# Two-layer adaLN block: bidirectional SSD, then windowed attention, each with MoE

A Trainium2 kernel in raw Bass, and a series of changes to it. Each change is traced through the code, then its result is given.

The kernel runs five engine programs, one for each of sync, gpsimd, ScalarE, TensorE and VectorE, and orders them only by counting semaphores. The sync program loads constants and inputs and then streams weight units through a ring of six SBUF slots, waiting for an old unit's count before it reuses its slot. In the first layer TensorE projects 24 chunks, ScalarE copies each into a padded buffer `pre`, a five-tap convolution follows, and the chunks feed a state-space scan in both directions. `tmp`, `ssb` and `big` are overlaid with many views whose lifetimes follow one another. The second layer is windowed attention with a sink, and each layer ends in a mixture of experts.

## The inputs

The reference program's inputs, by name, type and shape:

~~~text
x: float32 [1, 256, 1024]
c: float32 [1, 1024]
ctx: float32 [1, 256, 1024]
c_ctx: float32 [1024]
ada_w: float32 [2, 1024, 6144]
ada_b: float32 [2, 6144]
norm1_w: float32 [2, 1024]
norm2_w: float32 [2, 1024]
ssd_in_w: float32 [1, 1024, 5184]
ssd_conv_w: float32 [1, 5, 3072]
ssd_conv_b: float32 [1, 3072]
ssd_dt_bias: float32 [1, 2, 32]
ssd_a_log: float32 [1, 2, 32]
ssd_d: float32 [1, 32]
ssd_norm_w: float32 [1, 2048]
ssd_out_w: float32 [1, 2048, 1024]
attn_qkv_w: float32 [1, 1024, 1536]
attn_sink: float32 [1, 16]
attn_out_w: float32 [1, 1024, 1024]
router_w: float32 [1024, 16]
router_bias: float32 [16]
moe_w_gate: float32 [2, 16, 1024, 512]
moe_w_up: float32 [2, 16, 1024, 512]
moe_w_down: float32 [2, 16, 512, 1024]
shared_w_gate: float32 [2, 1024, 512]
shared_w_up: float32 [2, 1024, 512]
shared_w_down: float32 [2, 512, 1024]
final_norm_w: float32 [1024]
~~~

## The kernel

This version passes the check below. Parts that the changes do not touch are left out, as marked.

~~~python
from contextlib import ExitStack
import numpy as np
import concourse.bass as bass
from concourse import mybir
F32 = mybir.dt.float32
BF16 = mybir.dt.bfloat16
ALU = mybir.AluOpType
ACT = mybir.ActivationFunctionType
AX = mybir.AxisListType
P = 128
D = 1024
KD = D // P
S = 256
T = 2 * S
NT = T // P
EPS = 1e-6
DI = 2048
KI = DI // P
NH = 32
HP = 64
NG = 4
HG = NH // NG
GW = HG * HP
NCONV = (DI + 2 * NG * P) // P
TAPS = 5
PADS = (TAPS - 1) // 2
SEG = S + 2 * PADS
QH = 16
KVH = 4
HD = 64
SCALE = HD ** -0.5
WINDOW = 128
GRID_W = 64
NE = 16
FE = 512
KF = FE // P
NEG = -1e30
SLOTS = 6
SLOT = 2048
UC = 256
ADA_U = 6 * D // UC
XBC0 = DI
TILE_ORDER = [2, 3, 0, 1]
def host_constants():
    import ml_dtypes
    k = np.arange(P)
    ident = np.eye(P, dtype=np.float32)
    tri_f = (k[:, None] <= k[None, :]).astype(np.float32)
    tri_b = (k[:, None] >= k[None, :]).astype(np.float32)
    rope_m = np.zeros((P, P), np.float32)
    pairs = HD // 4
    for m in range(P):
        base, half = m - (m % (2 * pairs)), (m // pairs) % 2
        p = m % pairs
        if half == 0:
            rope_m[base + pairs + p, m] = -1.0
        else:
            rope_m[base + p, m] = 1.0
    tok = np.arange(S)
    pos = np.stack([tok // GRID_W, tok % GRID_W], axis=0).astype(np.float32)
    inv = (np.float32(10000.0) ** (-np.arange(pairs, dtype=np.float32) / np.float32(pairs))).astype(np.float32)
    axis = (k % HD) // (2 * pairs)
    ang = (pos[axis] * inv[k % pairs][:, None]).astype(np.float32)
    c32 = np.concatenate([ident, tri_f, tri_b, rope_m, np.cos(ang), np.sin(ang)], axis=1).astype(np.float32)
    mask_f = np.where(k[None, :] >= k[:, None], 0.0, NEG)
    mask_b = np.where(k[None, :] <= k[:, None], 0.0, NEG)
    am = []
    for b in range(S // P):
        diff = np.abs(np.arange(S)[None, :] - (b * P + k)[:, None])
        am += [np.where(diff <= WINDOW, 0.0, NEG), np.zeros((P, S))]
    c16 = np.concatenate([ident, mask_f, mask_b] + am, axis=1).astype(ml_dtypes.bfloat16)
    erev = np.tile(np.concatenate([np.arange(NE, 0, -1), np.arange(4, 0, -1)]).astype(np.float32), (P, 1))
    return c32, c16, erev
class Unit:
    def __init__(self, index, parts, arrived):
        self.index, self.parts, self.slot, self.arrived = index, parts, index % SLOTS, arrived
def plan_units(kinds):
    counts = [0] * SLOTS
    units, index = {}, 0
    for name, n, parts in kinds:
        units[name] = []
        for _ in range(n):
            counts[index % SLOTS] += 16 * parts
            units[name].append(Unit(index, parts, counts[index % SLOTS]))
            index += 1
    return units
def build(nc, a, out):
    units = plan_units([("ada0", ADA_U, 1), ("xbc", NCONV // 2, 1), ("ada1", ADA_U, 1), ("z", DI // UC, 1),
                        ("out", KD, 1), ("moe0", (NE + 1) * 6, 1), ("q", 4, 1), ("k", 1, 1), ("v", 1, 1),
                        ("ao", D // UC, 1), ("moe1", (NE + 1) * 6, 1)])
    order = [(n, v) for n in ("ada0", "xbc", "ada1", "z", "out") for v in range(len(units[n]))]
    order1 = [(n, v) for n in ("q", "k", "v", "ao") for v in range(len(units[n]))]
    with ExitStack() as ctx:
        def sb(name, shape, dt=F32):
            return ctx.enter_context(nc.sbuf_tensor(name, shape, dt))
        def sem(name):
            return ctx.enter_context(nc.semaphore(name))
        ring = sb("ring", [P, SLOTS, SLOT])
        hT = sb("hT", [P, KD, T])
        aT = sb("aT", [P, KD, T])
        big = sb("big", [P, 8192])
        ssb = sb("ssb", [P, 10240])
        tmp = sb("tmp", [P, 8192])
        c32 = sb("c32", [P, 4 * P + 2 * S])
        c16 = sb("c16", [P, 3 * P + 2 * T], BF16)
        erev = sb("erev", [P, NE + 4])
        ones = sb("ones", [P, P])
        mean = sb("mean", [P, P])
        par = sb("par", [P, 312])
        cs = sb("cs", [P, 2, KD])
        mod = sb("mod", [P, 2, 48, 2])
        amod = sb("amod", [P, 2, 2, KD, 2])
        rstd = sb("rstd", [P, T])
        rw = sb("rw", [P, KD, NE])
        rb = sb("rb", [P, NE])
        sink = sb("sink", [P, QH])
        comb = sb("comb", [P, NT, NE])
        dtb = sb("dtb", [P, 64])
        expa = sb("expa", [P, 64])
        dskip = sb("dskip", [P, NH])
        dt = sb("dt", [P, NT, 64])
        cum = sb("cum", [P, NT, 64])
        ncum = sb("ncum", [P, NT, 64])
        ecum = sb("ecum", [P, NT, 64])
        wdt = sb("wdt", [P, NT, 64])
        cdec = sb("cdec", [P, NT, 64])
        cumT = sb("cumT", [64, T])
        small = sb("small", [P, 16])
        ps = ctx.enter_context(nc.psum_tensor("ps", [P, 8, 512], F32))
        ident, tri_f, tri_b = c32[:, 0:P], c32[:, P:2 * P], c32[:, 2 * P:3 * P]
        rope_m, cosT, sinT = c32[:, 3 * P:4 * P], c32[:, 4 * P:4 * P + S], c32[:, 4 * P + S:4 * P + 2 * S]
        identb = c16[:, 0:P]
        dmask = [c16[:, P:2 * P], c16[:, 2 * P:3 * P]]
        amask = [c16[:, 3 * P + b * T:3 * P + (b + 1) * T] for b in range(2)]
        xtok = big[:, 0:4096].rearrange("p (t n) -> p t n", t=NT)
        xs = big[:, :].rearrange("p (t n) -> p t n", t=NT)
        BT = ssb[:, 0:2048].rearrange("p (g n) -> p g n", g=NG)
        CT = ssb[:, 2048:4096].rearrange("p (g n) -> p g n", g=NG)
        BK = ssb[:, 4096:6144].rearrange("p (t n) -> p t n", t=NT)
        E = ssb[:, 6144:10240].rearrange("p (b h i) -> p b h i", b=2, h=16)
        wdtw = ssb[:, 6144:6656].rearrange("p (k n) -> p k n", k=KD)
        sp = [ssb[:, 6656 + 256 * n:6912 + 256 * n] for n in range(8)]
        packs = tmp[:, 0:384].rearrange("p (i n) -> p i n", i=3)
        pre = [tmp[:, 520 * n:520 * n + 520].rearrange("p (s n) -> p s n", s=2) for n in range(3)]
        cacc = [tmp[:, 1560 + 512 * n:2072 + 512 * n] for n in range(2)]
        xsT = [tmp[:, 2584 + 512 * n:3096 + 512 * n] for n in range(2)]
        dtx = [[tmp[:, 1024 * b + 512 * d:1024 * b + 512 * d + 512] for d in range(2)] for b in range(2)]
        wx = [tmp[:, 2048 + 512 * n:2560 + 512 * n] for n in range(2)]
        H = [[tmp[:, 3072 + 512 * (3 * d + n):3584 + 512 * (3 * d + n)] for n in range(3)] for d in range(2)]
        yb = [tmp[:, 6144 + 512 * n:6656 + 512 * n] for n in range(2)]
        cbs = [tmp[:, 7168 + 512 * n:7680 + 512 * n] for n in range(2)]
        yT = ssb[:, 0:8192].rearrange("p (k n) -> p k n", k=KI)
        junk = ssb[:, 8192:10240]
        sz = [tmp[:, 512 * n:512 * n + 512] for n in range(2)]
        acc = big[:, 0:4096].rearrange("p (t n) -> p t n", t=NT)
        hid = big[:, 4096:6144].rearrange("p (k n) -> p k n", k=KF)
        sg = [big[:, 6144 + 512 * n:6656 + 512 * n] for n in range(2)]
        rt = [tmp[:, 64 * n:64 * n + 64] for n in range(16)]
        QT = big[:, 0:2048].rearrange("p (c n) -> p c n", c=8)
        KT = big[:, 2048:3072].rearrange("p (c n) -> p c n", c=2)
        V = big[:, 3072:4096].rearrange("p (t n) -> p t n", t=NT)
        O = big[:, 4096:6144].rearrange("p (b n) -> p b n", b=2)
        oT = big[:, 6144:8192].rearrange("p (k n) -> p k n", k=8)
        rq = [ssb[:, 512 * n:512 * n + 512] for n in range(2)]
        pr = [ssb[:, 1024 + 512 * n:1536 + 512 * n] for n in range(2)]
        prT = [ssb[:, 2048 + 512 * n:2560 + 512 * n] for n in range(2)]
        KX = ssb[:, 5120:6144].rearrange("p (c n) -> p c n", c=2)
        rmx = ssb[:, 3072:3104]
        mxa = ssb[:, 3104:3136]
        nmx = ssb[:, 3136:3168]
        den = ssb[:, 3168:3200]
        esk = ssb[:, 3200:3232]
        rden = ssb[:, 3232:3264]
        fnw = ssb[:, 4096:5120]
        fin = ssb[:, 6144:8192].rearrange("p (t n) -> p t n", t=2)
        fsq = ssb[:, 8192:9216]
        n_consts, n_packs, n_x, n_bc = 3, 9, 2, 5
        s_const, s_pack, s_x, s_bc = sem("consts_in"), sem("packs_in"), sem("x_in"), sem("rows_in")
        s_set = sem("memsets")
        s_w = [sem(f"unit_in{n}") for n in range(SLOTS)]
        s_pkT, s_par, s_cs = sem("packs_turned"), sem("params_ready"), sem("silu_c")
        s_xT, s_hd, s_ha = sem("x_turned"), sem("hT_by_dve"), sem("hT_by_act")
        s_ada, s_mod = sem("ada_units"), sem("mod_ready")
        s_sq, s_ms, s_rv, s_rs, s_nx, s_a = (sem("squares"), sem("mean_square"), sem("recip_ms"), sem("rstd_ready"),
# ... lines 185 to 213 left out
        NOUT = [2 * NT, NT]
        TOK = [T, S]
        GU0 = [0, (NE + 1) * KF]
        Y0 = [0, (NE + 1) * NOUT[0]]
        def unit_free(name, v):
            return {"ada0": (s_ada, v + 1), "ada1": (s_ada, ADA_U + v + 1), "xbc": (s_ip, 2 * (v + 1)),
                    "z": (s_z, 2 * (v + 1)), "out": (s_op, v + 1), "q": (s_q, v + 1), "k": (s_kv, 1),
                    "v": (s_kv, 3), "ao": (s_ao, 2 * (v + 1))}[name]
        def expert_free(l, n, j):
            e = (NE + 1) * l + n
            if j in (0, 2):
                return s_gf, 2 * e + 1 + j // 2
            if j in (1, 3):
                return s_gu, GU0[l] + KF * n + j + 1
            if j == 4:
                return s_y4, e + 1
            return s_yn4, Y0[l] + NOUT[l] * (n + 1)
        def cols(w, c0, width):
            return w[:, c0:c0 + width].rearrange("(k p) n -> p k n", p=P)
        def unit_source(name, v):
            if name in ("ada0", "ada1"):
                return cols(a["ada_w"][int(name[3])], v * UC, UC)
            if name == "xbc":
                c0 = XBC0 + DI + v * UC if v < 4 else XBC0 + (v - 4) * UC
                return cols(a["ssd_in_w"][0], c0, UC)
            if name == "z":
                return cols(a["ssd_in_w"][0], v * UC, UC)
            if name == "out":
                return cols(a["ssd_out_w"][0], v * P, P)
            if name == "q":
                return cols(a["attn_qkv_w"][0], v * UC, UC)
            if name == "k":
                return cols(a["attn_qkv_w"][0], QH * HD, UC)
            if name == "v":
                return cols(a["attn_qkv_w"][0], QH * HD + KVH * HD, UC)
            if name == "ao":
                return cols(a["attn_out_w"][0], v * UC, UC)
        def slot(u, k=KD):
            return ring[:, u.slot, :].rearrange("p (k n) -> p k n", k=k)
        def arrived(eng, u, n=0):
            eng.wait_ge(s_w[u.slot], u.arrived + n * 16)
        block = ctx.enter_context(nc.Block())
        @block.sync
        def _(sp_):
            sp_.dma_start(c32[:, :], a["c32"]).then_inc(s_const, 16)
            sp_.dma_start(c16[:, :], a["c16"]).then_inc(s_const, 16)
            sp_.dma_start(erev[:, :], a["erev"]).then_inc(s_const, 16)
            packed = [(0, 0, a["ssd_conv_w"][0].rearrange("t (c p) -> (t c) p", p=P)),
                      (0, 120, a["final_norm_w"].rearrange("(c p) -> c p", p=P)),
                      (1, 0, a["ada_b"].rearrange("l (c p) -> (l c) p", p=P)),
                      (1, 96, a["norm1_w"].rearrange("l (c p) -> (l c) p", p=P)),
                      (1, 112, a["norm2_w"].rearrange("l (c p) -> (l c) p", p=P)),
                      (2, 0, a["ssd_norm_w"].rearrange("l (c p) -> (l c) p", p=P)),
                      (2, 16, a["ssd_conv_b"].rearrange("l (c p) -> (l c) p", p=P)),
                      (2, 40, a["c"].rearrange("l (c p) -> (l c) p", p=P)),
                      (2, 48, a["c_ctx"].rearrange("(c p) -> c p", p=P))]
            for i, r, src in packed:
                sp_.dma_start(packs[r:r + src.shape[0], i, :], src).then_inc(s_pack, 16)
            sp_.dma_start(xtok[:, 0:2, :], a["x"][0].rearrange("(t p) n -> p t n", p=P)).then_inc(s_x, 16)
            sp_.dma_start(xtok[:, 2:4, :], a["ctx"][0].rearrange("(t p) n -> p t n", p=P)).then_inc(s_x, 16)
            events = []
            def load(name, v):
                u = units[name][v]
                if u.index >= SLOTS:
                    s, n = events[u.index - SLOTS]
                    sp_.wait_ge(s, n)
                sp_.dma_start(slot(u, KI if name == "out" else KD), unit_source(name, v)).then_inc(s_w[u.slot], 16)
                events.append(unit_free(name, v))
            def expert_units(l, n, gate, up, down):
                for j in range(6):
                    u = units[f"moe{l}"][j]
                    if not isinstance(n, int):
                        s, c = expert_free(l, n - 1, j)
                        sp_.wait_ge(s, c)
                    else:
                        s, c = events[u.index - SLOTS]
                        sp_.wait_ge(s, c)
                    h = j // 2
                    if j < 4:
                        src = (gate, up)[j % 2][:, h * UC:(h + 1) * UC].rearrange("(k p) n -> p k n", p=P)
                        dst = slot(u)
                    else:
                        src = down[(j - 4) * 2 * P:(j - 3) * 2 * P, :].rearrange("(k p) n -> p k n", p=P)
                        dst = slot(u, 2)
                    sp_.dma_start(dst, src).then_inc(s_w[u.slot], 16)
            def moe(l):
                expert_units(l, 0, a["shared_w_gate"][l], a["shared_w_up"][l], a["shared_w_down"][l])
                with sp_.Fori(0, NE) as e:
                    one = bass.ds(e, 1)
                    expert_units(l, e + 1, a["moe_w_gate"][l, one].rearrange("o k n -> (o k) n"),
                                 a["moe_w_up"][l, one].rearrange("o k n -> (o k) n"),
                                 a["moe_w_down"][l, one].rearrange("o k n -> (o k) n"))
                for n in range(NE + 1):
                    events.extend(expert_free(l, n, j) for j in range(6))
            for name, v in order:
                load(name, v)
            moe(0)
            for name, v in order1:
                load(name, v)
            moe(1)
            for t in range(2):
                sp_.wait_ge(s_fo, t + 1)
                sp_.dma_start(out[0, t * P:(t + 1) * P, :], fin[:, t, :]).then_inc(s_fin, 16)
            sp_.wait_ge(s_fin, 32)
        @block.gpsimd
        def _(pool):
            pool.memset(ones[:, :], 1.0).then_inc(s_set, 1)
            pool.memset(mean[:, :], 1.0 / D).then_inc(s_set, 1)
            pool.wait_ge(s_pkT, 1)
            for n in range(3):
                pool.memset(pre[n][:, :, 0:PADS], 0.0).then_inc(s_set, 1)
                pool.memset(pre[n][:, :, PADS + S:SEG], 0.0).then_inc(s_set, 1)
            def heads(v, col):
                return v[:, col:col + HG].unsqueeze(2).to_broadcast([P, HG, HP])
            def per_head(v):
                return v.rearrange("p (h n) -> p h n", h=HG)
            pool.wait_ge(s_trev, 20)
            pool.wait_ge(s_wdt, 1)
            for g in range(NG):
                cg = slice(g * GW, (g + 1) * GW)
                for q, (d, t) in enumerate([(0, 2), (1, 3), (0, 3), (1, 2), (0, 0), (1, 1)]):
                    n = 6 * g + q
                    if n >= 2:
                        pool.wait_ge(s_b4, 7 * ((n - 2) // 6) + (n - 2) % 6 + 2)
                    pool.tensor_tensor(per_head(wx[n % 2]), per_head(xs[:, t, cg]), heads(wdt[:, t, :], d * NH + g * HG),
                                       ALU.mult).then_inc(s_wx, 1)
                for i, t in enumerate(TILE_ORDER):
                    s = 4 * g + i
                    if s >= 2:
                        pool.wait_ge(s_Y, s - 1)
                    for d in range(2):
                        pool.tensor_tensor(per_head(dtx[s % 2][d]), per_head(xs[:, t, cg]),
                                           heads(dt[:, t, :], d * NH + g * HG), ALU.mult).then_inc(s_dtx, 1)
                    pool.wait_ge(s_dtx, 2 * s + 2)
                    pool.tensor_tensor(per_head(xs[:, t, cg]), per_head(xs[:, t, cg]), heads(dskip[:, :], g * HG),
                                       ALU.mult).then_inc(s_pl, 1)
                    pool.wait_ge(s_pl, s + 1)
                    pool.wait_ge(s_yo, s + 1)
                    pool.tensor_tensor(xs[:, t, cg], xs[:, t, cg], yb[s % 2], ALU.add).then_inc(s_y, 1)
        @block.scalar
        def _(act):
            act.dma_start(wdtw, a["ssd_in_w"][0][:, DI + NCONV * P:DI + NCONV * P + 64].rearrange("(k p) n -> p k n", p=P))\
                .then_inc(s_bc, 16)
            act.dma_start(rw[:, :, :], a["router_w"].rearrange("(k p) n -> p k n", p=P)).then_inc(s_bc, 16)
            rows = [(dtb[:, :], a["ssd_dt_bias"].rearrange("l d h -> (l d h)")),
                    (expa[:, :], a["ssd_a_log"].rearrange("l d h -> (l d h)")),
                    (dskip[:, :], a["ssd_d"].rearrange("l h -> (l h)")),
                    (rb[:, :], a["router_bias"]), (sink[:, :], a["attn_sink"].rearrange("l h -> (l h)"))]
            for dst, src in rows:
                act.dma_start(dst, src.partition_broadcast(P)).then_inc(s_bc, 16)
            act.wait_ge(s_par, 1)
            act.activation(cs[:, :, :], par[:, 296:312].rearrange("p (c k) -> p c k", c=2), ACT.Silu).then_inc(s_cs, 1)
            for k in range(1, KD, 2):
                act.wait_ge(s_xT, k + 1)
                act.copy(hT[:, k, :], ps[:, (k + 1) % 8, :]).then_inc(s_ha, 1)
            def norm_modulate(l, m, n, ready):
                i = 2 * l + m
                for k in range(KD):
                    ready(k)
                    act.activation(aT[:, k, 0:n], hT[:, k, 0:n], ACT.Square).then_inc(s_sq, 1)
                act.wait_ge(s_rv, i + 1)
                act.activation(rstd[:, 0:n], rstd[:, 0:n], ACT.Sqrt).then_inc(s_rs, 1)
                if i == 0:
                    act.wait_ge(s_mod, 3)
                elif l == 1 and m == 0:
                    act.wait_ge(s_mod, 6)
                for k in range(KD):
                    act.wait_ge(s_nx, KD * i + k + 1)
                    for q in range(n // S):
                        ins = act.activation(aT[:, k, q * S:(q + 1) * S], aT[:, k, q * S:(q + 1) * S], ACT.Identity,
                                             bias=mod[:, l, 24 * m + k, q:q + 1], scale=amod[:, l, m, k, q:q + 1])
                    ins.then_inc(s_a, 1)
            def ready0(k):
                if k % 2:
                    act.wait_ge(s_ha, k // 2 + 1)
                else:
                    act.wait_ge(s_hd, k // 2 + 1)
            norm_modulate(0, 0, T, ready0)
            act.wait_ge(s_sp, 2)
            act.activation(sp[1], sp[1], ACT.Exp, scale=-1.0).then_inc(s_spe, 1)
            act.wait_ge(s_bc, 16 * 7)
            act.activation(expa[:, :], expa[:, :], ACT.Exp).then_inc(s_spe, 1)
            def decays():
                act.wait_ge(s_cumv, 4)
                act.activation(ecum[:, :, :], cum[:, :, :], ACT.Exp).then_inc(s_exps, 1)
                act.activation(cdec[:, :, :], cdec[:, :, :], ACT.Exp).then_inc(s_exps, 1)
                act.activation(wdt[:, :, :], wdt[:, :, :], ACT.Exp).then_inc(s_exps, 1)
            def conv_in(i):
                act.wait_ge(s_ip, i + 1)
                if i >= 3:
                    act.wait_ge(s_conv, i - 2)
                else:
                    act.wait_ge(s_set, 8)
                act.copy(pre[i % 3][:, :, PADS:PADS + S], ps[:, i % 3, :].rearrange("p (s n) -> p s n", s=2))\
                    .then_inc(s_pre, 1)
            def conv_silu(i):
                act.wait_ge(s_conv, i + 1)
                if i < 4:
                    dst = BT[:, i, :]
                elif i < 8:
                    dst = CT[:, i - 4, :]
                else:
                    dst = xsT[i % 2]
                    if i >= 10:
                        act.wait_ge(s_tr, i - 5)
                act.activation(dst, cacc[i % 2], ACT.Silu).then_inc(s_sil, 1)
            def tokens(i):
                if 4 <= i < 8:
                    return
                j = i if i < 4 else i - 4
                act.wait_ge(s_tr, j + 1)
                src = ps[:, 3 + j % 2, :].rearrange("p (t n) -> p t n", t=NT)
                dst = BK[:, :, i * P:(i + 1) * P] if i < 4 else xs[:, :, (i - 8) * P:(i - 7) * P]
                act.copy(dst, src).then_inc(s_trev, 1)
            for i in range(NCONV + 3):
                if i < NCONV:
                    conv_in(i)
                if 0 <= i - 1 < NCONV:
                    conv_silu(i - 1)
                if 0 <= i - 3 < NCONV:
                    tokens(i - 3)
            decays()
            for s in range(4 * NG):
                g, t = s // 4, TILE_ORDER[s % 4]
                if s >= 2:
                    act.wait_ge(s_Y, s - 1)
                for q in range(4):
                    act.wait_ge(s_R, 4 * s + q + 1)
                    for j in range(4):
                        h = 4 * q + j
                        col = (h // HG) * NH + g * HG + h % HG
                        ins = act.activation(E[:, s % 2, h, :], ps[:, q, j * P:(j + 1) * P], ACT.Exp,
                                             bias=ncum[:, t, col:col + 1])
                    ins.then_inc(s_E, 1)
# ... lines 448 to 463 left out
                def expert(e):
                    for f in range(KF):
                        q = KF * e + f
                        act.wait_ge(s_gu, GU0[l] + q + 1)
                        if not (isinstance(e, int) and q < 2):
                            act.wait_ge(s_hid, GU0[l] + q - 1)
                        act.activation(sg[f % 2][:, 0:n], ps[:, 2 * (f % 2), 0:n], ACT.Silu).then_inc(s_sg, 1)
# ... lines 471 to 490 left out
            def probs(n):
                act.wait_ge(s_mx, 3 * n + 3)
                if n >= 2:
                    act.wait_ge(s_pt, n - 1)
                act.activation(pr[n % 2], ps[:, n % 2, :], ACT.Exp, bias=nmx[:, n:n + 1], scale=SCALE,
                               accum_out=den[:, n:n + 1]).then_inc(s_p, 1)
            def turned(n):
                act.wait_ge(s_pt, n + 1)
                if n >= 2:
                    act.wait_ge(s_pv, n - 1)
                act.copy(prT[n % 2], ps[:, 2 + n % 2, :]).then_inc(s_ptv, 1)
# ... lines 502 to 519 left out
        def _(pe):
            pe.wait_ge(s_const, 16 * n_consts)
            pe.wait_ge(s_pack, 16 * n_packs)
            for i, rows in enumerate((P, P, 56)):
                ins = pe.transpose(ps[:, 0, i * P:i * P + rows], packs[0:rows, i, :], ident[0:rows, 0:rows])
            ins.then_inc(s_pkT, 1)
            pe.wait_ge(s_x, 32)
            for k in range(KD):
                if k == 7:
                    pe.wait_ge(s_par, 1)
                for t in range(NT):
                    ins = pe.transpose(ps[:, (k + 1) % 8, t * P:(t + 1) * P], xtok[:, t, k * P:(k + 1) * P], ident)
                ins.then_inc(s_xT, 1)
            def ada(l, bank):
                for v, u in enumerate(units[f"ada{l}"]):
                    arrived(pe, u)
                    w = slot(u)
                    for c in range(2):
                        j = 2 * (2 * v + c)
                        for k in range(KD):
                            ins = pe.matmul(ps[:, bank, j:j + 2], w[:, k, c * P:(c + 1) * P], cs[:, :, k],
                                            start=(k == 0), stop=(k == KD - 1))
                    ins.then_inc(s_ada, 1)
            def mean_square(i, n, bank):
                for k in range(KD):
                    pe.wait_ge(s_sq, KD * i + k + 1)
                    ins = pe.matmul(ps[:, bank, 0:n], mean[:, :], aT[:, k, 0:n], start=(k == 0), stop=(k == KD - 1))
                ins.then_inc(s_ms, 1)
            pe.wait_ge(s_set, 2)
            pe.wait_ge(s_hd, 4)
            pe.wait_ge(s_ha, 4)
# ... lines 551 to 560 left out
            def turn_chunk(i):
                if 4 <= i < 8:
                    return
                j = i if i < 4 else i - 4
                pe.wait_ge(s_sil, i + 1)
                if j >= 2:
                    pe.wait_ge(s_trev, j - 1)
                src = BT[:, i, :] if i < 4 else xsT[i % 2]
                for t in range(NT):
                    ins = pe.transpose(ps[:, 3 + j % 2, t * P:(t + 1) * P], src[:, t * P:(t + 1) * P], ident)
                ins.then_inc(s_tr, 1)
            for i in range(NCONV + 2):
# ... lines 573 to 593 left out
                if i == 10:
                    pe.wait_ge(s_cumv, 1)
                    for t in range(NT):
                        ins = pe.transpose(ps[0:64, 5, t * P:(t + 1) * P], cum[:, t, :], ident)
                    ins.then_inc(s_cT, 1)
            pe.wait_ge(s_pre, NCONV)
            ada(1, 0)
            def cb(g):
                if g:
                    pe.wait_ge(s_b4v, 7 * g)
                else:
                    pe.wait_ge(s_trev, 20)
                for t in range(NT):
                    ins = pe.matmul(ps[:, 4, t * P:(t + 1) * P], BT[:, g, t * P:(t + 1) * P],
                                    CT[:, g, t * P:(t + 1) * P], start=True, stop=True)
                ins.then_inc(s_b4, 1)
            def states(g):
                for q, (d, t) in enumerate([(0, 2), (1, 3), (0, 3), (1, 2), (0, 0), (1, 1)]):
                    pe.wait_ge(s_b4v, 7 * g + q + 1)
                    pe.wait_ge(s_wx, 6 * g + q + 1)
                    pe.matmul(ps[:, 4, :], BK[:, t, g * P:(g + 1) * P], wx[q % 2], start=True, stop=True).then_inc(s_b4, 1)
            def cum_rows(s):
                g, t = s // 4, TILE_ORDER[s % 4]
                for q in range(4):
                    if s:
                        pe.wait_ge(s_E, 4 * (s - 1) + q + 1)
                    d = q // 2
                    bank = ps[:, q, :].rearrange("p (h i) -> p h i", h=4)
                    pe.matmul(bank, identb, dmask[d].unsqueeze(1).to_broadcast([P, 4, P]), start=True, stop=False,
                              skip_group_check=True)
                    for j in range(4):
                        h = 4 * q + j
                        col = d * NH + g * HG + h % HG
                        ins = pe.matmul(bank[:, j, :], ident[0:64, col:col + 1].to_broadcast([64, P]),
                                        cumT[:, t * P:(t + 1) * P], start=False, stop=(j == 3), skip_group_check=True)
                    ins.then_inc(s_R, 1)
            def y_off(s):
                g, t = s // 4, TILE_ORDER[s % 4]
                if s:
                    pe.wait_ge(s_yo, s)
                pe.wait_ge(s_b4v, 7 * g + 7)
                lhs = CT[:, g, t * P:(t + 1) * P]
                if t != 2:
                    ins = pe.matmul(ps[:, 6, :], lhs, H[0][{3: 0, 0: 1, 1: 2}[t]], start=True, stop=True)
                if t != 3:
                    ins = pe.matmul(ps[:, 7, :], lhs, H[1][{2: 0, 1: 1, 0: 2}[t]], start=True, stop=True)
                ins.then_inc(s_off, 1)
            def y_diag(s):
                pe.wait_ge(s_dtx, 2 * s + 2)
                pe.wait_ge(s_M, 2 * s + 2)
                for h in range(HG):
                    for d in range(2):
                        ins = pe.matmul(ps[:, 5, h * HP:(h + 1) * HP], E[:, s % 2, d * HG + h, :],
                                        dtx[s % 2][d][:, h * HP:(h + 1) * HP], start=(d == 0), stop=(d == 1))
                ins.then_inc(s_Y, 1)
            pe.wait_ge(s_mod, 4)
            pe.wait_ge(s_cTv, 1)
            pe.wait_ge(s_exps, 3)
            cb(0)
            states(0)
            cum_rows(0)
            for s in range(4 * NG):
                if s + 1 < 4 * NG:
                    cum_rows(s + 1)
                y_off(s)
                y_diag(s)
                if s % 4 == 3 and s // 4 + 1 < NG:
                    cb(s // 4 + 1)
                    states(s // 4 + 1)
            pe.wait_ge(s_E, 16 * NG)
            for b in range(16):
                u = units["z"][b // 2]
                arrived(pe, u)
                if b >= 4:
                    pe.wait_ge(s_sz, b - 3)
                w = slot(u)
                for i in range(2):
                    t = 2 * (b % 2) + i
                    for k in range(KD):
                        ins = pe.matmul(ps[:, b % 4, i * UC:(i + 1) * UC], aT[:, k, t * P:(t + 1) * P], w[:, k, :],
                                        start=(k == 0), stop=(k == KD - 1))
                ins.then_inc(s_z, 1)
            pe.wait_ge(s_yn, NT)
            for k in range(KI):
                if k >= 4:
                    if k % 2:
                        pe.wait_ge(s_yta, (k - 4) // 2 + 1)
                    else:
                        pe.wait_ge(s_ytd, (k - 4) // 2 + 1)
                for t in range(NT):
                    ins = pe.transpose(ps[:, 4 + k % 4, t * P:(t + 1) * P], xs[:, t, k * P:(k + 1) * P], ident)
                ins.then_inc(s_yt, 1)
            pe.wait_ge(s_sz, 16)
            for m in range(KD):
                u = units["out"][m]
                arrived(pe, u)
                if m >= 4:
# ... lines 691 to 700 left out
            def moe_pe(l):
# ... lines 702 to 751 left out
                for k in range(KD):
                    for t in range(nt):
                        ins = pe.transpose(ps[:, k, t * P:(t + 1) * P], acc[:, t, k * P:(k + 1) * P], ident)
                    ins.then_inc(s_mt, 1)
            pe.wait_ge(s_ytd, 8)
# ... lines 757 to 796 left out
            def scores(n):
                b, h = divmod(n, QH)
                kv = h // 4
                lo = slice((h % 2) * HD, (h % 2 + 1) * HD)
                keys = KT if kv % 2 == h % 2 else KX
                if n >= 2:
                    pe.wait_ge(s_p, n - 1)
                pe.matmul(ps[:, n % 2, :], identb, amask[b], start=True, stop=False)
                pe.matmul(ps[:, n % 2, :], QT[lo, h // 2, b * P:(b + 1) * P], keys[lo, kv // 2, :], start=False, stop=True)\
                    .then_inc(s_sc, 1)
            def turn_probs(n):
                pe.wait_ge(s_p, n + 1)
                if n >= 2:
                    pe.wait_ge(s_ptv, n - 1)
                for j in range(NT):
                    ins = pe.transpose(ps[:, 2 + n % 2, j * P:(j + 1) * P], pr[n % 2][:, j * P:(j + 1) * P], ident)
                ins.then_inc(s_pt, 1)
            def pv(n):
                b, h = divmod(n, QH)
                kv = h // 4
                pe.wait_ge(s_ptv, n + 1)
                for j in range(NT):
                    ins = pe.matmul(ps[:, 4 + 2 * b + h // 8, (h % 8) * HD:(h % 8 + 1) * HD], prT[n % 2][:, j * P:(j + 1) * P],
                                    V[:, j, kv * HD:(kv + 1) * HD], start=(j == 0), stop=(j == NT - 1))
                ins.then_inc(s_pv, 1)
# ... lines 822 to 829 left out
            for k in range(8):
                for t in range(2):
                    ins = pe.transpose(ps[:, k // 2, (k % 2) * S + t * P:(k % 2) * S + (t + 1) * P],
                                       O[:, t, k * P:(k + 1) * P], ident)
                if k % 2:
                    ins.then_inc(s_ot, 1)
# ... lines 836 to 851 left out
            for t in range(2):
                for c in range(2):
                    pe.wait_ge(s_h2, 2 * KD)
                    for k in range(4):
                        ins = pe.transpose(ps[:, 2 * t + c, k * P:(k + 1) * P], hT[:, 4 * c + k, t * P:(t + 1) * P], ident)
                    ins.then_inc(s_ft, 1)
        @block.vector
        def _(dve):
            chain = [0]
            def link(ins):
                chain[0] += 1
                ins.then_inc(s_v, 1)
                dve.wait_ge(s_v, chain[0])
# ... lines 865 to 869 left out
            def modulation(l, bank):
                dve.wait_ge(s_ada, ADA_U * (l + 1))
                dve.tensor_tensor(mod[:, l, :, :], ps[:, bank, 0:96].rearrange("p (j c) -> p j c", c=2),
                                  par[:, P + 48 * l:P + 48 * (l + 1)].unsqueeze(2).to_broadcast([P, 48, 2]), ALU.add)\
                    .then_inc(s_mod, 1)
                dve.wait_ge(s_mod, 3 * l + 1)
                for m in range(2):
                    w = par[:, P + 96 + 16 * m + KD * l:P + 96 + 16 * m + KD * (l + 1)]
                    dve.scalar_tensor_tensor(out=amod[:, l, m, :, :], in0=mod[:, l, 8 + 24 * m:16 + 24 * m, :], scalar=1.0,
                                             in1=w.unsqueeze(2).to_broadcast([P, KD, 2]), op0=ALU.add, op1=ALU.mult)\
                        .then_inc(s_mod, 1)
            def norm(i, n, bank):
                dve.wait_ge(s_ms, i + 1)
                link(dve.tensor_scalar(rstd[:, 0:n], ps[:, bank, 0:n], EPS, None, ALU.add))
                dve.reciprocal(rstd[:, 0:n], rstd[:, 0:n]).then_inc(s_rv, 1)
                dve.wait_ge(s_rs, i + 1)
                for k in range(KD):
                    dve.tensor_tensor(aT[:, k, 0:n], hT[:, k, 0:n], rstd[:, 0:n], ALU.mult).then_inc(s_nx, 1)
# ... lines 888 to 912 left out
            def cum_copies():
                dve.wait_ge(s_cum, 1)
                dve.tensor_copy(cum[:, :, :].rearrange("p t n -> p (t n)"), ps[:, 6, 0:256]).then_inc(s_cumv, 1)
                dve.tensor_copy(cdec[:, :, :].rearrange("p t n -> p (t n)"), ps[:, 7, 0:256]).then_inc(s_cumv, 1)
                dve.wait_ge(s_cumv, 2)
                dve.tensor_tensor(wdt[:, :, :], cdec[:, :, :], cum[:, :, :], ALU.subtract).then_inc(s_cumv, 1)
                dve.tensor_scalar(ncum[:, :, :], cum[:, :, :], -1.0, None, ALU.mult).then_inc(s_cumv, 1)
# ... lines 920 to 944 left out
            def heads(v, col):
                return v[:, col:col + HG].unsqueeze(2).to_broadcast([P, HG, HP])
            def per_head(v):
                return v.rearrange("p (h n) -> p h n", h=HG)
# ... lines 949 to 1016 left out
                def v(i, m=n):
                    return rt[i][:, 0:m]
                def e3(i):
                    return rt[i][:, 0:n].rearrange("p (t e) -> p t e", e=NE)
                def g4(i):
                    return rt[i][:, 0:n].rearrange("p (g e) -> p g e", e=4)
                def tg(i):
                    return rt[i][:, 0:4 * nt].rearrange("p (t g) -> p t g", g=4)
# ... lines 1025 to 1146 left out
_INS = ["x", "c", "ctx", "c_ctx", "ada_w", "ada_b", "norm1_w", "norm2_w", "ssd_in_w", "ssd_conv_w", "ssd_conv_b",
# ... lines 1148 to 1150 left out
def kernel(**inputs):
    import concourse.bacc as bacc
    from concourse.bass_utils import run_bass_kernel_spmd
    nc = bacc.Bacc("TRN2", target_bir_lowering=False, num_devices=1)
    arrays = {n: np.ascontiguousarray(inputs[n]) for n in _INS}
    arrays["c32"], arrays["c16"], arrays["erev"] = host_constants()
    aps = {n: nc.dram_tensor(f"in_{n}", v.shape, mybir.dt.from_np(v.dtype), kind="ExternalInput").ap()
           for n, v in arrays.items()}
    out = nc.dram_tensor("out", (1, S, D), F32, kind="ExternalOutput").ap()
    build(nc, aps, out)
    r = run_bass_kernel_spmd(nc, [{f"in_{n}": v for n, v in arrays.items()}], core_ids=[0])
    return r.results[0]["out"]
~~~

## The check

Each version is built for the chip and then run in the instruction-level simulator with its race detector on. The run must end, and the outputs must be finite and agree with the reference within bounds. A version can fail by a data race (a PSUM bank conflict among them), a semaphore race, a deadlock, NaN or inf, wrong values, a read of memory that it has not written, or a refusal by the build. The simulator fills memory that was never written with NaN and refuses most reads of bytes that still belong to an earlier tile.

## Change 1, to the kernel above

~~~diff
--- before.py
+++ after.py
@@ -403,7 +403,7 @@
                 if i >= 3:
                     act.wait_ge(s_conv, i - 2)
                 else:
-                    act.wait_ge(s_set, 8)
+                    act.wait_ge(s_set, 9)
                 act.copy(pre[i % 3][:, :, PADS:PADS + S], ps[:, i % 3, :].rearrange("p (s n) -> p s n", s=2))\
                     .then_inc(s_pre, 1)
             def conv_silu(i):
~~~

The change raises the count of `s_set` that the ScalarE program waits for in `conv_in`, for chunks below 3, from 8 to 9. Two things are to be checked: whether the increments that the gpsimd program gives `s_set` reach the count awaited in `conv_in`, and whether the memsets of the edges of `pre` are complete before the convolution reads those edges.

The gpsimd program increments `s_set` once for `ones`, once for `mean`, and twice in each of the three passes of `for n in range(3):`, for the edges of `pre[n]`. That is 2 + 6 = 8. Its later instructions increment `s_wx`, `s_dtx`, `s_pl` and `s_y`, never `s_set`. `conv_in(0)` waits for 9, so the ScalarE program stops there for good.

The last edge memset supplies the eighth increment, so a count of 8 already stands for all six edges. The convolution never comes to read them, because the copy into `pre[0]`, which raises `s_pre`, stands behind the wait.

The other engines then stop in turn. `conv_silu(0)` sits behind the same ScalarE wait, so `s_sil` stays at 0 and TensorE cannot pass `pe.wait_ge(s_sil, i + 1)` in `turn_chunk(0)`. gpsimd is held at `pool.wait_ge(s_trev, 20)`, a semaphore that ScalarE raises in `tokens`. The sync program waits on `s_ip` for ring slots that TensorE no longer frees. Nobody can raise `s_set` again, and the programs deadlock.

Verdict: it deadlocks.

Result: the version deadlocked.

~~~text
DeadlockException: Deadlock detected!
simulate(): machine quiescent with 24 timeline(s) still parked — deadlock:
  core 0 I-123: parked on SemWait { wait: SyncWait { sync_type: semaphore, id: 125, ant_name: Some("in_proj"), wait_mode: sem_ge_imm, wait_value: Some(4), wait_reg: None }, receive_overhead_ns: 0 }
  core 0 I-2158: parked on DeviceAcquire { device: Engine { engine: PE, component: WAIT_STAGE }, role: OTHER, parts: DeviceParts { mask: 65535, mode: 0 } }
  core 0 I-2158: parked on SemWait { wait: SyncWait { sync_type: semaphore, id: 128, ant_name: Some("conv_silu"), wait_mode: sem_ge_imm, wait_value: Some(1), wait_reg: None }, receive_overhead_ns: 29 }
  core 0 I-2159: parked on DeviceAcquire { device: Engine { engine: PE, component: WAIT_STAGE }, role: OTHER, parts: DeviceParts { mask: 65535, mode: 0 } }
[cut]
~~~

## Change 2, to the kernel above

~~~diff
--- before.py
+++ after.py
@@ -42,7 +42,6 @@
 XBC0 = DI
 TILE_ORDER = [2, 3, 0, 1]
 def host_constants():
-    import ml_dtypes
     k = np.arange(P)
     ident = np.eye(P, dtype=np.float32)
     tri_f = (k[:, None] <= k[None, :]).astype(np.float32)
@@ -68,7 +67,7 @@
     for b in range(S // P):
         diff = np.abs(np.arange(S)[None, :] - (b * P + k)[:, None])
         am += [np.where(diff <= WINDOW, 0.0, NEG), np.zeros((P, S))]
-    c16 = np.concatenate([ident, mask_f, mask_b] + am, axis=1).astype(ml_dtypes.bfloat16)
+    c16 = np.concatenate([ident, mask_f, mask_b] + am, axis=1).astype(np.float32)
     erev = np.tile(np.concatenate([np.arange(NE, 0, -1), np.arange(4, 0, -1)]).astype(np.float32), (P, 1))
     return c32, c16, erev
 class Unit:
@@ -140,6 +139,7 @@
         E = ssb[:, 6144:10240].rearrange("p (b h i) -> p b h i", b=2, h=16)
         wdtw = ssb[:, 6144:6656].rearrange("p (k n) -> p k n", k=KD)
         sp = [ssb[:, 6656 + 256 * n:6912 + 256 * n] for n in range(8)]
+        c16f = tmp[:, 4096:4096 + 3 * P + 2 * T]
         packs = tmp[:, 0:384].rearrange("p (i n) -> p i n", i=3)
         pre = [tmp[:, 520 * n:520 * n + 520].rearrange("p (s n) -> p s n", s=2) for n in range(3)]
         cacc = [tmp[:, 1560 + 512 * n:2072 + 512 * n] for n in range(2)]
@@ -256,7 +256,7 @@
         @block.sync
         def _(sp_):
             sp_.dma_start(c32[:, :], a["c32"]).then_inc(s_const, 16)
-            sp_.dma_start(c16[:, :], a["c16"]).then_inc(s_const, 16)
+            sp_.dma_start(c16f, a["c16"]).then_inc(s_const, 16)
             sp_.dma_start(erev[:, :], a["erev"]).then_inc(s_const, 16)
             packed = [(0, 0, a["ssd_conv_w"][0].rearrange("t (c p) -> (t c) p", p=P)),
                       (0, 120, a["final_norm_w"].rearrange("(c p) -> c p", p=P)),
@@ -319,6 +319,8 @@
         def _(pool):
             pool.memset(ones[:, :], 1.0).then_inc(s_set, 1)
             pool.memset(mean[:, :], 1.0 / D).then_inc(s_set, 1)
+            pool.wait_ge(s_const, 16 * n_consts)
+            pool.tensor_copy(c16[:, :], c16f).then_inc(s_set, 1)
             pool.wait_ge(s_pkT, 1)
             for n in range(3):
                 pool.memset(pre[n][:, :, 0:PADS], 0.0).then_inc(s_set, 1)
@@ -403,7 +405,7 @@
                 if i >= 3:
                     act.wait_ge(s_conv, i - 2)
                 else:
-                    act.wait_ge(s_set, 8)
+                    act.wait_ge(s_set, 9)
                 act.copy(pre[i % 3][:, :, PADS:PADS + S], ps[:, i % 3, :].rearrange("p (s n) -> p s n", s=2))\
                     .then_inc(s_pre, 1)
             def conv_silu(i):
@@ -646,6 +648,7 @@
                         ins = pe.matmul(ps[:, 5, h * HP:(h + 1) * HP], E[:, s % 2, d * HG + h, :],
                                         dtx[s % 2][d][:, h * HP:(h + 1) * HP], start=(d == 0), stop=(d == 1))
                 ins.then_inc(s_Y, 1)
+            pe.wait_ge(s_set, 9)
             pe.wait_ge(s_mod, 4)
             pe.wait_ge(s_cTv, 1)
             pe.wait_ge(s_exps, 3)
~~~

The change sends `c16` from the host as float32, stages it in `c16f` inside `tmp`, has gpsimd cast it into the bf16 tile, raises the count of one wait on `s_set` and adds another on TensorE. Two things are to be checked: whether no other write touches the columns of `c16f` between the DMA and the cast, and whether every TensorE read of `c16` is ordered after the cast.

`c16f` covers 3 * 128 + 2 * 512 = 1408 columns of `tmp`, from 4096 to 5503. The host array is float32 and equally wide. `packs`, `pre`, `cacc` and `xsT`, the views of the early phase, all end by column 3608. `H` overlays `c16f`, but it holds the states that TensorE forms in `states`, behind the new TensorE wait. The cast waits for `s_const` at 48, which three DMAs of 16 reach only when all have landed. So the columns stay untouched from the DMA to the cast.

gpsimd gives `s_set` 2 increments for `ones` and `mean`, 1 for the cast and 6 for the edges of `pre`, which makes 9. A count of 9 therefore needs the cast complete. It is reachable, since up to its last edge memset gpsimd waits only for `s_const` and for `s_pkT`, raised by transposes that read `c32` and `packs`. TensorE waits for 9 ahead of `cb(0)`, and `cum_rows` and `scores`, which read `identb`, `dmask` and `amask`, follow. `conv_in` awaits the same 9, so all six edges are also written before `s_pre` rises.

Verdict: it passes the check.

Result: the version passed the check.

## Change 3, on top of change 2

~~~diff
--- before.py
+++ after.py
@@ -648,7 +648,6 @@
                         ins = pe.matmul(ps[:, 5, h * HP:(h + 1) * HP], E[:, s % 2, d * HG + h, :],
                                         dtx[s % 2][d][:, h * HP:(h + 1) * HP], start=(d == 0), stop=(d == 1))
                 ins.then_inc(s_Y, 1)
-            pe.wait_ge(s_set, 9)
             pe.wait_ge(s_mod, 4)
             pe.wait_ge(s_cTv, 1)
             pe.wait_ge(s_exps, 3)
~~~

The change removes the TensorE wait for `s_set` to reach 9 that stood ahead of the wait on `s_mod`. Two things are to be checked: whether the waits left on TensorE order the gpsimd `tensor_copy` into `c16` before the reads of `identb` and `dmask` in `cum_rows`, and whether the wait in `conv_in` on `s_set` covers that copy before `s_pre` is raised.

`cum_rows` reads `identb` and `dmask`, both views of `c16`. Ahead of `cum_rows(0)` in the TensorE program stands `pe.wait_ge(s_pre, NCONV)`, with NCONV = (2048 + 2 * 4 * 128) / 128 = 24. `s_pre` rises by one with each ScalarE copy in `conv_in`, so 24 means that every copy has finished, that of chunk 0 included. TensorE is thus ordered behind whatever chunk 0 had to wait for, and `scores` comes later in the same program.

`conv_in(0)` waits for `s_set` at 9. In the version it starts from, gpsimd raises `s_set` twice for `ones` and `mean`, once for the cast and six times for the edges, exactly 9. The Trainium skill's page "PSUM — Partial Sum Buffer" states that an update attached to an engine instruction fires on its completion, so 9 includes a finished cast.

The chain runs from the cast through `s_set` at 9, the ScalarE copies and `s_pre` at 24 to `cum_rows`. It also puts the read of `c16f` before `states(0)`, whose results go to the overlapping `H`.

Verdict: it passes the check.

Result: the version passed the check.

## Change 4, to the kernel above

~~~diff
--- before.py
+++ after.py
@@ -646,6 +646,7 @@
                         ins = pe.matmul(ps[:, 5, h * HP:(h + 1) * HP], E[:, s % 2, d * HG + h, :],
                                         dtx[s % 2][d][:, h * HP:(h + 1) * HP], start=(d == 0), stop=(d == 1))
                 ins.then_inc(s_Y, 1)
+            pe.wait_ge(s_set, 9)
             pe.wait_ge(s_mod, 4)
             pe.wait_ge(s_cTv, 1)
             pe.wait_ge(s_exps, 3)
~~~

The change adds a TensorE wait for `s_set` to reach 9 ahead of the waits on `s_mod`, `s_cTv` and `s_exps`. Two things are to be checked: whether the gpsimd instructions that increment `s_set` bring it to the count awaited, and whether none of those instructions depends on TensorE work that comes after the new wait.

In this kernel gpsimd increments `s_set` for `ones`, for `mean`, and for six edge memsets of `pre`, two in each of three passes. The total is 8, and the rest of its program raises `s_wx`, `s_dtx`, `s_pl` and `s_y`. The new TensorE line awaits 9, a count that no instruction supplies.

The edge memsets wait only for `s_pkT`, which TensorE raises with its first transposes. None of the eight depends on work behind the new wait, so `s_set` does reach 8, and it stays there.

TensorE therefore never issues `cb(0)`, and `s_b4` stays at 0. gpsimd forms `wx` for n = 0 and 1, and for n = 2 waits for `s_b4` at 7 * 0 + 0 + 2 = 2. ScalarE waits for `s_R` at 1, which `cum_rows(0)` would raise. The sync program has loaded `z` units 0 to 5 into the six slots, and for unit 6 it waits for `s_z` at 2, raised in a TensorE loop beyond the same wait. Every engine ends up waiting on TensorE, and TensorE on a missing ninth increment.

Verdict: it deadlocks.

Result: the version deadlocked.

~~~text
DeadlockException: Deadlock detected!
simulate(): machine quiescent with 28 timeline(s) still parked — deadlock:
  core 0 I-193: parked on SemWait { wait: SyncWait { sync_type: semaphore, id: 154, ant_name: Some("z_proj"), wait_mode: sem_ge_imm, wait_value: Some(2), wait_reg: None }, receive_overhead_ns: 0 }
  core 0 I-2912: parked on SemWait { wait: SyncWait { sync_type: semaphore, id: 104, ant_name: Some("memsets"), wait_mode: sem_ge_imm, wait_value: Some(9), wait_reg: None }, receive_overhead_ns: 12 }
  core 0 I-379: parked on SemWait { wait: SyncWait { sync_type: semaphore, id: 142, ant_name: Some("cb_or_state"), wait_mode: sem_ge_imm, wait_value: Some(2), wait_reg: None }, receive_overhead_ns: 35 }
[cut]
~~~

## Change 5, on top of change 2

~~~diff
--- before.py
+++ after.py
@@ -405,7 +405,7 @@
                 if i >= 3:
                     act.wait_ge(s_conv, i - 2)
                 else:
-                    act.wait_ge(s_set, 9)
+                    act.wait_ge(s_set, 8)
                 act.copy(pre[i % 3][:, :, PADS:PADS + S], ps[:, i % 3, :].rearrange("p (s n) -> p s n", s=2))\
                     .then_inc(s_pre, 1)
             def conv_silu(i):
~~~

The change lowers the count of `s_set` that `conv_in` waits for, for chunks below 3, from 9 to 8. Two things are to be checked: whether the last memset of an edge of `pre[2]` is ordered before the convolution reads that edge, and whether the cast into `c16` is ordered before the TensorE reads in `cum_rows`.

gpsimd raises `s_set` nine times in the version it starts from: 2 for `ones` and `mean`, 1 for the cast, 6 for the edges. The ninth belongs to `pool.memset(pre[n][:, :, PADS + S:SEG], 0.0)` with n = 2, which zeroes columns 258 and 259 of each 260-column segment of `pre[2]`. The Trainium skill's "GPSIMD Engine Reference" says that completion gates only what waits on the instruction's semaphore. `conv_in` goes on at 8, which the first eight instructions supply, so the copy of chunk 2 can raise `s_pre` while the ninth memset is unfinished.

The convolution has 5 taps over 256 positions. The tap at shift 3 covers columns 3 to 258 and is the first to reach that trailing edge. The printed chain to it, `s_set`, `conv_in`, `s_pre`, is one increment short, so this VectorE read of `tmp` races with the gpsimd write.

The cast is the third increment, and TensorE waits for 9 before `cum_rows`, so that place holds. That wait follows `pe.wait_ge(s_pre, NCONV)` and cannot order the convolution of chunk 2.

Verdict: it fails with a data race.

Result: the version failed with a data race.

~~~text
RaceCondition: Single-core race (core 0)
READ(tmp) without proper synchronization with prior op WRITE(tmp) which is Pool instruction #13, but this READ is only synchronized with Pool instructions through #12.
Prior Instruction I-375 :  PL Memset out=[dt.float32@tmp_set+1298:[[8192, 128], [260, 2], [1, 2]]] mode=Const constant=0  update:S[memsets]++1
[cut]
~~~
